# A change to a kernel

A Trainium2 kernel in Tile for eight cores. Each change is traced through the code before it is run; then its result is given, and at the end why.

## The reference

~~~python
import jax, jax.numpy as jnp
from jax import lax
import numpy as np
D_MODEL = 1024
BATCH = 1
SEQ = 1024
DEPTH = 1
GRID_W = 64
D_MIX = D_MODEL
D_ATTN = D_MIX // 2
D_FOUR = D_MIX - D_ATTN
N_HEADS_A = 8
HEAD_DIM = D_ATTN // N_HEADS_A
WIN_H = 8
WIN_W = 16
N_FOUR_GROUPS = 8
FOUR_GROUP_DIM = D_FOUR // N_FOUR_GROUPS
D_PROJ = 3 * D_ATTN + D_FOUR
N_EXPERT_GROUPS = 4
EXPERTS_PER_GROUP = 8
N_EXPERTS = N_EXPERT_GROUPS * EXPERTS_PER_GROUP
TOP_K_FINE = 2
D_EXPERT = D_MODEL // 4
RMS_EPS = 1e-6
kernel_name = "hymba_natten_fnet_hiermoe_encoder"
def rmsnorm(x, g):
    xf = x.astype(jnp.float32)
    y = xf * lax.rsqrt(jnp.mean(xf * xf, axis=-1, keepdims=True) + RMS_EPS)
    return (y * g.astype(jnp.float32)).astype(x.dtype)
def neighbourhood_attention(q, k, v, rpb):
    b, t, h, dh = q.shape
    rows = t // GRID_W
    kh = min(WIN_H, rows)
    q = q.reshape(b, rows, GRID_W, h, dh)
    k = k.reshape(b, rows, GRID_W, h, dh)
    v = v.reshape(b, rows, GRID_W, h, dh)
    cols = jnp.arange(GRID_W)
    col_start = jnp.clip(cols - WIN_W // 2, 0, GRID_W - WIN_W)
    col_idx = col_start[:, None] + jnp.arange(WIN_W)[None, :]
    dc = col_idx - cols[:, None] + (WIN_W - 1)
    scale = HEAD_DIM ** -0.5
    def row_block(r):
        rs = jnp.clip(r - kh // 2, 0, rows - kh)
        k_rows = lax.dynamic_slice_in_dim(k, rs, kh, axis=1)
        v_rows = lax.dynamic_slice_in_dim(v, rs, kh, axis=1)
        k_win = k_rows[:, :, col_idx]
        v_win = v_rows[:, :, col_idx]
        q_row = lax.dynamic_index_in_dim(q, r, axis=1, keepdims=False)
        s = jnp.einsum('bchd,bicjhd->bhcij', q_row, k_win).astype(jnp.float32) * scale
        dr = rs + jnp.arange(kh) - r + (WIN_H - 1)
        bias = rpb[:, dr[None, :, None], dc[:, None, :]]
        s = s + bias.astype(jnp.float32)[None]
        p = jax.nn.softmax(s.reshape(b, h, GRID_W, kh * WIN_W), axis=-1)
        p = p.reshape(b, h, GRID_W, kh, WIN_W).astype(v.dtype)
        return jnp.einsum('bhcij,bicjhd->bchd', p, v_win)
    o = lax.map(row_block, jnp.arange(rows))
    return jnp.moveaxis(o, 0, 1).reshape(b, t, h * dh)
def fourier_mix(u, w_four, b_four):
    b, t, _ = u.shape
    ug = u.reshape(b, t, N_FOUR_GROUPS, FOUR_GROUP_DIM).astype(jnp.float32)
    f = jnp.fft.fft2(ug, axes=(1, 3), norm="ortho").real
    y = jnp.einsum('btgc,gcd->btgd', f, w_four.astype(jnp.float32)).reshape(b, t, D_FOUR)
    return (y + b_four.astype(jnp.float32)).astype(u.dtype)
def hybrid_mixer(xn, w_in, rpb, w_four, b_four, g_attn_out, g_four_out, w_out):
    b, t, _ = xn.shape
    proj = xn @ w_in
    q, k, v, u = jnp.split(proj, [D_ATTN, 2 * D_ATTN, 3 * D_ATTN], axis=-1)
    q = q.reshape(b, t, N_HEADS_A, HEAD_DIM)
    k = k.reshape(b, t, N_HEADS_A, HEAD_DIM)
    v = v.reshape(b, t, N_HEADS_A, HEAD_DIM)
    o_a = neighbourhood_attention(q, k, v, rpb)
    o_f = fourier_mix(u, w_four, b_four)
    merged = jnp.concatenate([rmsnorm(o_a, g_attn_out), rmsnorm(o_f, g_four_out)], axis=-1)
    return merged @ w_out
def hierarchical_moe(x, w_rc, b_rc, w_rf, b_rf, w_gate, w_up, w_down):
    b, t, d = x.shape
    n = b * t
    xt = x.reshape(n, d)
    coarse = (xt @ w_rc).astype(jnp.float32) + b_rc.astype(jnp.float32)
    coarse_p = jax.nn.softmax(coarse, axis=-1)
    g_w, g_idx = lax.top_k(coarse_p, 1)
    fine = ((xt @ w_rf).astype(jnp.float32) + b_rf.astype(jnp.float32))
    fine = fine.reshape(n, N_EXPERT_GROUPS, EXPERTS_PER_GROUP)
    fine_sel = jnp.take_along_axis(fine, g_idx[:, :, None], axis=1)[:, 0]
    f_val, f_idx = lax.top_k(fine_sel, TOP_K_FINE)
    f_w = jax.nn.softmax(f_val, axis=-1) * g_w
    expert_id = g_idx * EXPERTS_PER_GROUP + f_idx
    combine = jnp.sum(jax.nn.one_hot(expert_id, N_EXPERTS, dtype=jnp.float32)
                      * f_w[..., None], axis=1)
    y = jnp.zeros((n, d), jnp.float32)
    for e in range(N_EXPERTS):
        hdn = jax.nn.silu(xt @ w_gate[e]) * (xt @ w_up[e])
        y = y + combine[:, e:e + 1] * (hdn @ w_down[e]).astype(jnp.float32)
    return y.astype(x.dtype).reshape(b, t, d)
def setup_float32(seed: int = 0) -> dict:
    key = jax.random.key(0)
    ks = jax.random.split(key, 18)
    f32 = jnp.float32
    nrm = lambda k, shape, s: jax.random.normal(k, shape, f32) * s
    gain = lambda k, shape: 1.0 + 0.05 * jax.random.normal(k, shape, f32)
    return {
        "x": jax.random.normal(ks[0], (BATCH, SEQ, D_MODEL), f32),
        "norm_mix": gain(ks[1], (DEPTH, D_MODEL)),
        "w_in": nrm(ks[2], (DEPTH, D_MODEL, D_PROJ), D_MODEL ** -0.5),
        "rpb": nrm(ks[3], (DEPTH, N_HEADS_A, 2 * WIN_H - 1, 2 * WIN_W - 1), 0.5),
        "w_four": nrm(ks[4], (DEPTH, N_FOUR_GROUPS, FOUR_GROUP_DIM, FOUR_GROUP_DIM), FOUR_GROUP_DIM ** -0.5),
        "b_four": nrm(ks[5], (DEPTH, D_FOUR), 0.02),
        "g_attn_out": gain(ks[6], (DEPTH, D_ATTN)),
        "g_four_out": gain(ks[7], (DEPTH, D_FOUR)),
        "w_out": nrm(ks[8], (DEPTH, D_MIX, D_MODEL), D_MIX ** -0.5),
        "norm_moe": gain(ks[9], (DEPTH, D_MODEL)),
        "w_router_coarse": nrm(ks[10], (DEPTH, D_MODEL, N_EXPERT_GROUPS), D_MODEL ** -0.5),
        "b_router_coarse": nrm(ks[11], (DEPTH, N_EXPERT_GROUPS), 0.01),
        "w_router_fine": nrm(ks[12], (DEPTH, D_MODEL, N_EXPERTS), D_MODEL ** -0.5),
        "b_router_fine": nrm(ks[13], (DEPTH, N_EXPERTS), 0.01),
        "w_gate": nrm(ks[14], (DEPTH, N_EXPERTS, D_MODEL, D_EXPERT), D_MODEL ** -0.5),
        "w_up": nrm(ks[15], (DEPTH, N_EXPERTS, D_MODEL, D_EXPERT), D_MODEL ** -0.5),
        "w_down": nrm(ks[16], (DEPTH, N_EXPERTS, D_EXPERT, D_MODEL), D_EXPERT ** -0.5),
        "norm_final": gain(ks[17], (D_MODEL,)),
    }
def reference_float32(x, norm_mix, w_in, rpb, w_four, b_four, g_attn_out, g_four_out, w_out,
              norm_moe, w_router_coarse, b_router_coarse, w_router_fine, b_router_fine,
              w_gate, w_up, w_down, norm_final):
    h = x
    for layer in range(DEPTH):
        xn = rmsnorm(h, norm_mix[layer])
        h = h + hybrid_mixer(xn, w_in[layer], rpb[layer], w_four[layer], b_four[layer],
                             g_attn_out[layer], g_four_out[layer], w_out[layer])
        hn = rmsnorm(h, norm_moe[layer])
        h = h + hierarchical_moe(hn, w_router_coarse[layer], b_router_coarse[layer],
                                 w_router_fine[layer], b_router_fine[layer],
                                 w_gate[layer], w_up[layer], w_down[layer])
    return rmsnorm(h, norm_final)
_drawn_inputs = setup_float32
def setup_float32(seed=0):
    import zlib
    import numpy as np
    out = dict(_drawn_inputs(seed))
    spreads = {}
    factors = {'b_router_coarse': 13.188, 'b_router_fine': 4.128}
    for name, (base, spread) in spreads.items():
        noise = np.random.default_rng([zlib.crc32(name.encode()), seed]).standard_normal(out[name].shape)
        drawn = base * np.exp(spread * noise) if base else spread * noise
        out[name] = __import__('jax').numpy.asarray(drawn.astype(out[name].dtype))
    for name, factor in factors.items():
        out[name] = (out[name] * factor).astype(out[name].dtype)
    return out
def setup_inputs():
    return {k: jnp.asarray(v).astype(jnp.bfloat16) for k, v in setup_float32(0).items()}
def reference(**inputs):
    out = reference_float32(**{k: v.astype(jnp.float32) for k, v in inputs.items()})
    return jax.tree.map(lambda v: v.astype(jnp.bfloat16), out)
~~~

## The kernel

This version passes the check below. Parts that the changes do not touch are left out, as marked.

~~~python
import contextlib
import numpy as np
import ml_dtypes
import concourse.bass as bass
import concourse.tile as tile
from concourse import mybir
from concourse.libnrt import (
    TRN2_NUM_CORES_PER_NODE,
    PhysicalAddress,
    get_dma_mask_from_physical,
    logical_to_physical_core_id,
)
F32 = mybir.dt.float32
BF = mybir.dt.bfloat16
U32 = mybir.dt.uint32
OP = mybir.AluOpType
AF = mybir.ActivationFunctionType
AX = mybir.AxisListType
CORES = ("core_a", "core_b", "hbm")
GROUPS = [list(range(8))]
EPS = 1e-6
CAPS = (48, 32, 32)
BUF = (0, 0, 1, 2)
ROOM = 128
NEG = -1.0e30
def input_shard_spec():
    return {
        "rpb": (None, CORES, None, None),
        "w_four": (None, CORES, None, None),
        "b_four": (None, CORES),
        "w_gate": (None, CORES, None, None),
        "w_up": (None, CORES, None, None),
        "w_down": (None, CORES, None, None),
    }
def _consts():
# ... lines 36 to 44 left out
    slots = np.tile(np.arange(1, 129)[None, :], (128, 1))
# ... lines 46 to 53 left out
    ch[:64, 64:] = np.sin(ang) / 8
    alt = np.zeros((128, 1024))
    alt[0] = np.where(np.arange(1024) % 2 == 0, 1.0, -1.0) / 32
    alt[1] = 1.0
    tw = np.zeros((128, 8, 4, 9))
    tw[..., 0] = p[:, None, None]
    tw[..., 1] = 128.0 * np.arange(8)[None, :, None] - 4096.0
    tw[..., 4] = 1.0
    for e in range(4):
        tw[:, :, e, 8] = CAPS[BUF[e]] * np.arange(8)[None, :] - 4096.0
    early = np.concatenate([ident, ones, flip, mask, ch], axis=1).astype(bf)
    eye = np.eye(64)
    fold = np.block([[eye, eye], [eye, -eye]])
    late = np.concatenate([alt, upper, slots, tw.reshape(128, -1), fold], axis=1).astype(bf)
    t = np.arange(512)
    k = np.arange(513)
    ang = 2 * np.pi * ((t[:, None] * k[None]) % 1024) / 1024
    dft = np.stack([np.cos(ang) / 32, -np.sin(ang) / 32])
    dft = dft.reshape(2, 4, 128, 513).transpose(2, 0, 1, 3).reshape(128, -1).astype(bf)
    io = np.zeros((128, 2), np.float32)
# ... lines 74 to 76 left out
def _route(phys, logical, node_id):
    dst = logical_to_physical_core_id(logical - logical % 8, node_id, trn_type="TRN2")
    return dst, get_dma_mask_from_physical(phys, dst)
def _routes_alike():
    return all(
        logical_to_physical_core_id(g, 0, trn_type="TRN2") == logical_to_physical_core_id(g, 1, trn_type="TRN2")
        for g in range(TRN2_NUM_CORES_PER_NODE)
    )
def _gather_on_first(tc, cc, pieces):
    n = TRN2_NUM_CORES_PER_NODE if _routes_alike() else 4 * TRN2_NUM_CORES_PER_NODE
    total = sum(
        bin(_route(logical_to_physical_core_id(r, 0, trn_type="TRN2"), r, 0)[1]).count("1") for r in range(1, 8)
    )
    for arm in tc.SwitchCoreId([mybir.EngineType.Pool], n=n):
# ... lines 91 to 93 left out
        for o_, i_, sem in pieces:
            if rank == 0:
                cc.wait_inc(sem, total, acquire=[o_])
            else:
                cc.remote_dma(o_[:, rank, :], i_, remote_sem=sem, pid=pa.pnc, routing_id=pa.rid, dma_engine_mask=mask)
def kernel(tc, ins, outs):
    nc = tc.nc
    early_np, late_np, dft_np, io_np = _consts()
    cd = [nc.inline_tensor(a, name=n) for a, n in
          ((early_np, "early"), (late_np, "late"), (dft_np, "dft"), (io_np, "iotas"))]
    E = mybir.EngineType
    with contextlib.ExitStack() as st:
        st.enter_context(tc.manual_schedule(engines={E.PE, E.DVE, E.Activation, E.SP, E.Pool}))
        _body(tc, nc, ins, outs[0], st, cd)
def _body(tc, nc, ins, out, st, cd):
    V, S, G, T, SY = nc.vector, nc.scalar, nc.gpsimd, nc.tensor, nc.sync
    early_d, late_d, dft_d, io_d = cd
    sb = st.enter_context(tc.tile_pool(name="sb", bufs=1))
    wk = st.enter_context(tc.tile_pool(name="wk", bufs=2))
    ps = st.enter_context(tc.tile_pool(name="ps", bufs=5, space=bass.MemoryType.PSUM))
    pt = st.enter_context(tc.tile_pool(name="pt", bufs=2, space=bass.MemoryType.PSUM))
    pw = st.enter_context(tc.tile_pool(name="pw", bufs=1, space=bass.MemoryType.PSUM))
    dr = st.enter_context(tc.tile_pool(name="dr", bufs=1, space=bass.MemoryType.DRAM))
    def mm():
        return ps.tile([128, 512], F32, name="mm", tag="mm")
    def tp():
        return pt.tile([128, 1024], BF, name="tp", tag="tp")
    idle = pw.tile([128, 512], F32, name="idle")
    def warm(n):
        for _ in range(n):
            T.matmul(idle[:], lhsT=early[:, 0:128], rhs=early[:, 0:512], start=True, stop=True)
    def after(ins_, dep):
        tc.add_manual_dep(ins_.ins, dep.ins.name,
                          mybir.DependencyInfo(mybir.DependencyClass.Sync, mybir.DependencyReason.DATA),
                          reason="paced load")
    early = sb.tile([128, early_d.shape[1]], BF, name="earlyt")
    xa = sb.tile([128, 8, 1024], BF, name="xa", tag="xa")
    wi = sb.tile([128, 8, 4, 64], BF, name="wi")
    gmix = sb.tile([128, 8], BF, name="gmix")
    x2 = ins["x"][0]
    def load_x(q, i):
        q.dma_start(out=xa[:, i, :], in_=x2[i * 128 : (i + 1) * 128, :])
    S.dma_start(out=early[:], in_=early_d[:, :])
    load_x(SY, 0)
    S.dma_start(out=gmix[:], in_=ins["norm_mix"][0, :].rearrange("(p k) -> p k", k=8))
# ... lines 139 to 151 left out
    zero = sb.tile([128, 1024], BF, name="zero")
    rp = sb.tile([15, 160], BF, name="rp")
    G.memset(rp[:], 0.0)
    G.dma_start(out=rp[:, 64:95], in_=ins["rpb"][0, 0])
    half = sb.tile([128, 8], F32, name="half")
    G.memset(half[:], -0.5)
    rp_d = dr.tile([15, 160], BF, name="rp_d")
    bt = sb.tile([64, 15, 64], BF, name="bt")
    full = rp_d[:, :]
    toep = bass.AP(tensor=full.tensor, offset=full.offset + 16, ap=[[1, 64], [160, 15], [1, 64]])
    wf = sb.tile([64, 64], BF, name="wf")
    G.dma_start(out=wf[:], in_=ins["w_four"][0, 0])
    ab2 = sb.tile([2, 64], BF, name="ab2")
    G.dma_start(out=ab2[1:2, :], in_=ins["b_four"][:, :])
    wr = sb.tile([128, 8, 40], BF, name="wr")
    G.memset(wr[:], 0.0)
    br = sb.tile([128, 40], BF, name="br")
    G.memset(br[:], NEG)
    G.memset(zero[:], 0.0)
    xe = {e: sb.tile([128, 1024], BF, name=f"xe{e}") for e in range(1, 4)}
    G.dma_start(out=rp_d[:, :], in_=rp[:])
    G.memset(xe[1][:], 0.0)
    G.memset(xe[2][:], 0.0)
    G.dma_start(out=bt[:], in_=toep)
    dft = sb.tile([128, 2, 4, 513], BF, name="dftt", tag="dftt")
    dft_load = SY.dma_start(out=dft[:].rearrange("p a i k -> p (a i) k"),
                            in_=dft_d[:, :].rearrange("p (i k) -> p i k", k=513))
    late = sb.tile([128, late_d.shape[1]], BF, name="latet")
    SY.dma_start(out=late[:], in_=late_d[:, :])
    ga = sb.tile([128, 2, 4], BF, name="ga")
    SY.dma_start(out=ga[:, 0, :], in_=ins["g_attn_out"][0, :].rearrange("(p k) -> p k", k=4))
    SY.dma_start(out=ga[:, 1, :], in_=ins["g_four_out"][0, :].rearrange("(p k) -> p k", k=4))
    wo = sb.tile([128, 2, 4, 1024], BF, name="wo")
    for a in (1, 0):
        SY.dma_start(out=wo[:, a], in_=ins["w_out"][0, a * 512 : a * 512 + 512, :].rearrange("(p k) d -> p k d", k=4))
    alt, upper, slots = late[:, 0:1024], late[:, 1024:1152], late[:, 1152:1280]
    tw = late[:, 1280:1568].rearrange("p (r e c) -> p r e c", r=8, e=4)
    fold = late[:, 1568:1696]
    xo = sb.tile([128, 1024], BF, name="xo")
    SY.dma_start(out=xo[:], in_=ins["x"][0, bass.ds(pid * 128, 128), :])
    gmoe = sb.tile([128, 1024], BF, name="gmoe")
    SY.dma_start(out=gmoe[:], in_=ins["norm_moe"][0:1, :].to_broadcast([128, 1024]))
    SY.dma_start(out=wr[:, :, 0:4], in_=ins["w_router_coarse"][0].rearrange("(k p) c -> p k c", k=8))
    SY.dma_start(out=wr[:, :, 8:40], in_=ins["w_router_fine"][0].rearrange("(k p) c -> p k c", k=8))
    SY.dma_start(out=br[:, 0:4], in_=ins["b_router_coarse"][0:1, :].to_broadcast([128, 4]))
    SY.dma_start(out=br[:, 8:40], in_=ins["b_router_fine"][0:1, :].to_broadcast([128, 32]))
    io = sb.tile([128, 2], F32, name="io")
    SY.dma_start(out=io[:], in_=io_d[:, :])
    gfin = sb.tile([128, 1024], BF, name="gfin")
    wgu = sb.tile([128, 4, 8, 2, 256], BF, name="wgu")
    wd = sb.tile([128, 4, 2, 1024], BF, name="wd")
    hg_d = dr.tile([1024, 1024], BF, name="hg_d")
    y_d = [nc.dram_tensor(f"y_back{s}", [8 * c, 1024], BF) for s, c in enumerate(CAPS)]
    def load_gate(e, dep):
        a = SY.dma_start(out=wgu[:, e, :, 0, :], in_=ins["w_gate"][0, e].rearrange("(p k) f -> p k f", k=8))
        if dep is not None:
            after(a, dep)
    def load_up(e, dep=None):
        a = SY.dma_start(out=wgu[:, e, :, 1, :], in_=ins["w_up"][0, e].rearrange("(p k) f -> p k f", k=8))
        if dep is not None:
            after(a, dep)
    def load_down(e):
        SY.dma_start(out=wd[:, e], in_=ins["w_down"][0, e].rearrange("(p k) d -> p k d", k=2))
    load_gate(0, None)
    load_up(0)
    load_down(0)
    oi = sb.tile([128, 7, 8, 16], mybir.dt.int32, name="oi")
    of_ = sb.tile([128, 896], F32, name="of_")
    gmf = sb.tile([128, 8], F32, name="gmf")
    V.tensor_copy(out=gmf[:], in_=gmix[:])
# ... lines 222 to 224 left out
    mx = sb.tile([128, 128], BF, name="mx")
    my = sb.tile([128, 128], BF, name="my")
    xT = sb.tile([128, 8, 1024], BF, name="xT", tag="xT")
    ss = sb.tile([128, 8], F32, name="ss")
    ws = sb.tile([128, 8, 256], BF, name="ws", tag="ws")
    rstd = sb.tile([128, 8], F32, name="rstd")
    rb = sb.tile([128, 1024], F32, name="rb", tag="rb")
    qT = sb.tile([64, 1024], BF, name="qT", tag="qT")
    kT = sb.tile([64, 1024], BF, name="kT", tag="kT")
    vu = sb.tile([128, 1024], BF, name="vu", tag="vu")
    ur = sb.tile([128, 1025], BF, name="ur")
    G.memset(ur[:, 0:1], 0.0)
    ve = sb.tile([128, 8, 64], BF, name="ve")
    vo = sb.tile([128, 8, 64], BF, name="vo")
    ms = sb.tile([128, 8], F32, name="ms")
    def transpose_x(i):
        t = tp()
        for k in range(8):
            T.transpose(t[:, k * 128 : (k + 1) * 128], xa[:, i, bass.ds(k, 128, step=8)], ident)
        V.tensor_copy(out=xT[:, :, i * 128 : (i + 1) * 128], in_=t[:].rearrange("p (k t) -> p k t", k=8))
        junk = wk.tile([128, 1024], BF, name="junk", tag="junk")
        S.activation(junk[:], xa[:, i, :], AF.Square, accum_out=ss[:, i : i + 1])
    def mean_square(h):
        c4 = slice(4 * h, 4 * h + 4)
        V.tensor_scalar(ms[:, c4], ss[:, c4], 1.0 / 1024, EPS, op0=OP.mult, op1=OP.add)
        G.tensor_tensor(rstd[:, c4], ms[:, c4], half[:, 0:4], op=OP.pow)
    dgs = {}
    def row_diag(h):
        for i in range(4):
            dg = sb.tile([128, 128], BF, name="dg", tag=f"dg{4 * h + i}")
            rc = rstd[:, 4 * h + i : 4 * h + i + 1]
            if h == 0:
                V.tensor_scalar(dg[:], ident, rc, None, op0=OP.mult)
            else:
                S.activation(dg[:], ident, AF.Copy, scale=rc)
            dgs[h, i] = dg
    def row_scale(h):
        hs = slice(512 * h, 512 * h + 512)
        pr = mm()
        for i in range(4):
            T.matmul(pr[:, i * 128 : (i + 1) * 128], lhsT=ones, rhs=dgs[h, i][:], start=True, stop=True)
        S.copy(out=rb[:, hs], in_=pr[:])
    def project(h, c0):
        p_ = mm()
        hs = slice(512 * h, 512 * h + 512)
        for k in range(8):
            T.matmul(p_[:], lhsT=ws[:, k, c0 : c0 + 128], rhs=xT[:, k, hs], start=k == 0, stop=k == 7)
        return p_
    def put_qk(h, pq):
        hs = slice(512 * h, 512 * h + 512)
        V.tensor_tensor(qT[:, hs], pq[0:64, :], rb[0:64, hs], op=OP.mult)
        V.scalar_tensor_tensor(kT[:, hs], pq[64:128, :], 0.125, rb[64:128, hs], op0=OP.mult, op1=OP.mult)
    def put_vu(h, pv):
        hs = slice(512 * h, 512 * h + 512)
        V.tensor_tensor(vu[:, hs], pv[:], rb[:, hs], op=OP.mult)
        one = vu[64:128, 512 * h + 511 : 512 * h + 512]
        back = bass.AP(tensor=one.tensor, offset=one.offset, ap=[list(one.ap[0]), [-1, 512]])
        G.tensor_copy(out=ur[64:128, 513 - 512 * h : 1025 - 512 * h], in_=back)
    def v_tiles(dst, first, n, shift):
        p1 = mm()
        for i in range(n):
            T.matmul(p1[:, i * 64 : (i + 1) * 64],
                     lhsT=vu[0:64, shift + (first + i) * 128 : shift + (first + i + 1) * 128],
                     rhs=ident[0:64, 0:64], start=True, stop=True)
        S.copy(out=dst[:, first : first + n], in_=p1[:, 0 : n * 64].rearrange("p (i c) -> p i c", i=n))
    gaf = sb.tile([128, 8], F32, name="gaf")
    tb = sb.tile([128, 16, 64], BF, name="tb", tag="tb")
    tm = sb.tile([128, 8, 64], BF, name="tm")
    fs = sb.tile([128, 8, 64], BF, name="fs")
    fr = sb.tile([128, 8, 64], BF, name="fr")
    os_ = sb.tile([128, 8, 64], BF, name="os_")
    orr = sb.tile([128, 8, 64], BF, name="orr")
    abt = sb.tile([128, 4, 128], BF, name="abt")
    fo = {}
    f1 = sb.tile([128, 513], BF, name="f1")
    G.memset(f1[64:128, 512:513], 0.0)
    f2 = sb.tile([128, 512], BF, name="f2")
    def fourier_in():
        pa = mm()
        for i in range(4):
            T.matmul(pa[:, i * 128 : (i + 1) * 128], lhsT=vu[64:128, i * 128 : (i + 1) * 128],
                     rhs=mx[64:128, :], start=True, stop=False)
            T.matmul(pa[:, i * 128 : (i + 1) * 128], lhsT=ur[64:128, i * 128 : (i + 1) * 128],
                     rhs=my[64:128, :], start=False, stop=True)
        S.copy(out=abt[:], in_=pa[:].rearrange("p (i c) -> p i c", i=4))
        p5 = mm()
        T.matmul(p5[0:1, 0:64], lhsT=vu[64:128, 512:513], rhs=mx[64:128, 0:64], start=True, stop=True)
        V.tensor_copy(out=ab2[0:1, :], in_=p5[0:1, 0:64])
# ... lines 313 to 325 left out
        V.tensor_copy(out=f1[0:64, 512:513], in_=p5[0:64, 0:1])
        S.copy(out=f1[:, 0:512], in_=pc[:])
        one = f1[:, 512:513]
        back = bass.AP(tensor=one.tensor, offset=one.offset, ap=[list(one.ap[0]), [-1, 512]])
        G.tensor_copy(out=f2[:], in_=back)
    def fourier_out():
        py = mm()
        for j in range(8):
            src = f1[:, j * 128 : (j + 1) * 128] if j < 4 else f2[:, (j - 4) * 128 : (j - 3) * 128]
            T.matmul(py[:, j * 64 : (j + 1) * 64], lhsT=src, rhs=fold[:, 0:64] if j < 4 else fold[:, 64:128],
                     start=True, stop=True)
        f_op = S.copy(out=fs[:], in_=py[:].rearrange("p (i c) -> p i c", i=8))
        send(fr[:], fs[:], cc.sems[0], rearrange="R p S f -> S p R f")
        return f_op
    stash = {}
    def scores(j):
        re, ro = 2 * j, 2 * j + 1
        se, so = min(max(re - 4, 0), 8), min(max(ro - 4, 0), 8)
        sc = mm()
        for h, (r, s0) in enumerate(((re, se), (ro, so))):
            hp = slice(64 * h, 64 * h + 64)
            T.matmul(sc[hp, :], lhsT=qT[:, r * 64 : r * 64 + 64], rhs=kT[:, s0 * 64 : s0 * 64 + 512],
                     start=True, stop=True)
        stash[j] = (sc, se, so)
    def soften(j):
        sc, se, so = stash[j]
        edge = {0: 7, 1: 5, 6: 3, 7: 1}
        bias = tb[:, edge[j] : edge[j] + 8, :] if j in edge else tm[:]
        nm = sb.tile([128, 1], F32, name="nm", tag=f"nm{j % 4}")
        sn = sb.tile([128, 512], F32, name="sn", tag=f"sn{j % 2}")
        V.tensor_tensor_reduce(sn[:], sc[:], bias.rearrange("p b c -> p (b c)"), -1.0, 3.0e38,
                               op0=OP.add, op1=OP.min, accum_out=nm[:])
        pr_ = sb.tile([128, 512], BF, name="prb", tag=f"prb{j % 3}")
        rs = sb.tile([128, 1], F32, name="rs", tag=f"rs{j % 4}")
        S.activation(pr_[:], sn[:], AF.Exp, bias=nm[:], scale=-1.0, accum_out=rs[:])
        stash[j] = (pr_, rs, se, so)
    def weights_t(j):
        pr_, rs, se, so = stash[j]
        t = tp()
        for k in range(4):
            T.transpose(t[:, k * 128 : (k + 1) * 128], pr_[:, k * 128 : (k + 1) * 128], ident)
        pT = wk.tile([128, 512], BF, name="pT", tag="pT")
        if j % 2 == 1:
            S.copy(out=pT[:], in_=t[:, 0:512])
        stash[j] = (t, pT, rs, se, so)
    def weights_copy(j):
        t, pT, rs, se, so = stash[j]
        ri = sb.tile([128, 1], F32, name="ri", tag=f"ri{j % 3}")
        V.reciprocal(out=ri[:], in_=rs[:])
        if j % 2 == 0:
            V.tensor_copy(out=pT[:], in_=t[:, 0:512])
        stash[j] = (pT, ri, se, so)
    def values(j):
        pT, ri, se, so = stash[j]
        po = mm()
        for k in range(4):
            for h, s0 in ((0, se), (1, so)):
                vt = ve[:, s0 // 2 + k] if s0 % 2 == 0 else vo[:, s0 // 2 + k]
                T.matmul(po[64 * h : 64 * h + 64, 0:64], lhsT=pT[:, k * 128 + 64 * h : k * 128 + 64 * h + 64],
                         rhs=vt, start=k == 0, stop=k == 3)
        return V.tensor_scalar(os_[:, j, :], po[:, 0:64], ri[:], None, op0=OP.mult)
    rr = sb.tile([128, 2], F32, name="rr")
    rq = sb.tile([128, 2], F32, name="rq")
    hh = sb.tile([128, 1024], F32, name="hh")
    hb = sb.tile([128, 1024], F32, name="hb", tag="ws")
    hg = sb.tile([128, 1024], BF, name="hg")
    h2 = sb.tile([128, 4], F32, name="h2")
    def out_prep(a, src):
# ... lines 394 to 397 left out
        junk = wk.tile([128, 1024], BF, name="junk", tag="junk")
        S.activation(junk[:, 0:512], flat, AF.Square, accum_out=rr[:, a : a + 1])
        mT = wk.tile([128, 512], BF, name="mT", tag="mT")
# ... lines 401 to 408 left out
        return mT
    def out_mul(a, mT, dst, base, n):
        p_ = mm()
        ns = slice(n * 512, (n + 1) * 512)
        for k in range(4):
            T.matmul(p_[:], lhsT=mT[:, k * 128 : (k + 1) * 128], rhs=wo[:, a, k, ns], start=k == 0, stop=k == 3)
        V.scalar_tensor_tensor(dst[:, ns], p_[:], rq[:, a : a + 1], base[:, ns], op0=OP.mult, op1=OP.add)
        return ns
    cm = tc.collective(replica_groups=GROUPS, shared_outs=[fr[:], orr[:]], sems=2)
    cc = cm.__enter__()
    def send(o_, i_, sem, **pat):
        inc = cc.remote_dma_broadcast_einops(o_, i_, remote_sem=sem, **pat)
        cc.wait_inc(sem, inc, acquire=[o_])
    for i in range(4):
        transpose_x(i)
    mean_square(0)
    for k in range(8):
        w_op = V.tensor_scalar(ws[:, k, :], wi[:, k].rearrange("p b c -> p (b c)"), gmf[:, k : k + 1], None,
                               op0=OP.mult)
        if k == 7:
            after(dft_load, w_op)
    V.tensor_copy(out=mx[64:128, :], in_=pm[64:128, 0:128])
    V.tensor_copy(out=my[64:128, 0:64], in_=pm[64:128, 0:64])
    V.tensor_scalar(my[64:128, 64:128], pm[64:128, 64:128], -1.0, None, op0=OP.mult)
    row_diag(0)
    V.tensor_tensor(bt[:], bt[:], mask[0:64].unsqueeze(1).to_broadcast([64, 15, 64]), op=OP.add)
    pq0 = project(0, 0)
    pv0 = project(0, 128)
    for i in range(4, 8):
        transpose_x(i)
        if i == 4:
            row_scale(0)
    mean_square(1)
    halves_ = [slice(64 * h, 64 * h + 64) for h in range(2)]
    for b0, nb in ((0, 8), (8, 7)):
        pf = pt.tile([128, 512], F32, name="pf", tag="tp")
        for hp in halves_:
            T.matmul(pf[hp, 0 : nb * 64], lhsT=flip[0:64, 0:64], rhs=bt[:, b0 : b0 + nb, :], start=True, stop=True)
        for h, hp in enumerate(halves_):
            S.copy(out=tb[hp, b0 + h : b0 + h + nb, :], in_=pf[hp, 0 : nb * 64].rearrange("p (b c) -> p b c", c=64))
    put_qk(0, pq0)
    put_vu(0, pv0)
    row_diag(1)
    pq1 = project(1, 0)
    for h, hp in enumerate(halves_):
        G.tensor_copy(out=tm[hp, :, :], in_=tb[hp, 3 + h : 11 + h, :])
    scores(0)
    row_scale(1)
    soften(0)
    scores(1)
# ... lines 459 to 463 left out
    G.tensor_copy(out=gaf[:], in_=ga[:].rearrange("p a k -> p (a k)"))
    for step in range(9):
# ... lines 466 to 480 left out
        if step >= 1:
            o_op = values(step - 1)
        if 2 <= step <= 5:
            fourier_mid(step - 2)
        if step == 6:
            fourier_out()
    send(orr[:], os_[:], cc.sems[1], rearrange="R p S f -> S p R f")
    cm.__exit__(None, None, None)
    load_gate(1, o_op)
    load_up(1)
    load_down(1)
    for i in range(3):
        SY.dma_start(out=y_d[0][i * 128 : i * 128 + 128, :], in_=zero[:])
    G.memset(xe[3][:], 0.0)
    for b, (j0, c) in enumerate(zip((0, 3, 5), CAPS)):
        G.iota(oi[:, j0 : j0 + c // 16], pattern=[[16, c // 16], [c, 8], [1, 16]], base=1 + 128 * j0, channel_multiplier=0)
    G.tensor_copy(out=of_[:], in_=oi[:].rearrange("p a b c -> p (a b c)"))
    warm(5)
    hi = sb.tile([128, 1024], BF, name="hi", tag="vu")
    lo = sb.tile([128, 1024], BF, name="lo", tag="tb")
    w5s = sb.tile([128, 8, 5], F32, name="w5s")
    w5 = sb.tile([128, 8, 5], F32, name="w5")
    flags = sb.tile([128, 8], F32, name="flags")
    hgs = sb.tile([128, 8, 1024], BF, name="hgs", tag="xT")
    cm = tc.collective(replica_groups=GROUPS, shared_outs=[hgs[:], hg_d[:, :], w5[:], flags[:]], sems=6)
    cc = cm.__enter__()
# ... lines 507 to 511 left out
    for n in range(2):
        ns = out_mul(0, m0, hh, hb, n)
        V.tensor_tensor(hg[:, ns], hh[:, ns], gmoe[:, ns], op=OP.mult)
        send(hgs[:, :, ns], hg[:, ns], cc.sems[n], repeat="R p f -> S p R f")
        junk = wk.tile([128, 1024], BF, name="junk", tag="junk")
# ... lines 517 to 522 left out
    G.tensor_copy(out=hi[:], in_=hh[:])
    G.tensor_tensor(lo[:], hh[:], hi[:], op=OP.subtract)
    hT = sb.tile([128, 1024], BF, name="hT", tag="kT")
    for n in range(2):
        ns = slice(n * 512, (n + 1) * 512)
# ... lines 528 to 533 left out
    pre = sb.tile([128, 1], F32, name="pre")
# ... lines 535 to 538 left out
    lg = sb.tile([128, 40], F32, name="lg")
    V.scalar_tensor_tensor(lg[:], pl[:, 0:40], h2[:, 3:4], br[:], op0=OP.mult, op1=OP.add)
    sm = sb.tile([128, 16], F32, name="sm")
    fm = sb.tile([128, 4, 8], F32, name="fm")
    fe = sb.tile([128, 32], F32, name="fe")
    f8 = sb.tile([128, 8], F32, name="f8")
    V.tensor_copy(out=w5s[:, :, 4:5], in_=h2[:, 3:4].unsqueeze(1).to_broadcast([128, 8, 1]))
# ... lines 546 to 552 left out
    V.max(out=f8[:], in_=fmf)
    V.reciprocal(out=sm[:, 12:13], in_=sm[:, 1:2])
# ... lines 555 to 557 left out
    V.reciprocal(out=sm[:, 13:14], in_=sm[:, 3:4])
    V.tensor_scalar(w5s[:, :, 0:4], fe[:].rearrange("p (s e) -> p s e", s=8), sm[:, 13:14], sm[:, 12:13],
                    op0=OP.mult, op1=OP.mult)
    send(w5[:], w5s[:], cc.sems[2], rearrange="R p S f -> S p R f")
    for n, ns in enumerate((slice(0, 512), slice(512, 1024))):
        send(hg_d[:, ns], hg[:, ns], cc.sems[4 + n], repeat="R p f -> S (R p) f")
    yq = sb.tile([128, 7, 1024], BF, name="yq", tag="xa")
    oh = sb.tile([128, 32, 128], BF, name="oh", tag="dftt")
    ig = sb.tile([128, 4], U32, name="ig")
    isc = sb.tile([128, 4], U32, name="isc")
    sv = sb.tile([128, 4, 2], F32, name="sv")
    sl = sb.tile([128, 4, 9], F32, name="sl")
    far = sb.tile([128, 32], F32, name="far")
    pos = sb.tile([128, 32], F32, name="pos")
    tws = sb.tile([128, 8, 4, 9], BF, name="tws")
    w4 = w5[:, :, 0:4]
    rb5 = w5[:, :, 4:5].to_broadcast([128, 8, 4])
    mb = sb.tile([128, 8, 4], BF, name="mb")
    mbf = mb[:].rearrange("p r e -> p (r e)")
    px, ex, hx = {}, {}, {}
    def one_hot(e):
        for r in range(8):
            c = r * 4 + e
            V.tensor_scalar(oh[:, c, :], slots, pos[:, c : c + 1], None, op0=OP.is_equal)
    def slot_mm(e):
        px[e] = mm()
        for r in range(8):
            T.matmul(px[e][:, 0:9], lhsT=oh[:, r * 4 + e, :], rhs=tws[:, r, e, :], start=r == 0, stop=r == 7)
    def fetch(e):
        V.tensor_copy(out=sl[:, e], in_=px[e][:, 0:9])
        if e == 0:
            return
        V.scalar_tensor_tensor(ig[:, e : e + 1], sl[:, e, 0:1], 4096.0, sl[:, e, 1:2], op0=OP.add, op1=OP.add)
        G.indirect_dma_start(
            out=xe[e][:], out_offset=None, in_=hg_d[:, :],
            in_offset=bass.IndirectOffsetOnAxis(ap=ig[:, e : e + 1], axis=0),
            bounds_check=1023, oob_is_err=False,
        )
    def slot_data(e0):
        es = slice(e0, e0 + 2)
        op = V.scalar_tensor_tensor(isc[:, es], sl[:, es, 7], 4096.0, sl[:, es, 8], op0=OP.add, op1=OP.add)
        V.tensor_tensor(sv[:, es, 1], sl[:, es, 5], sl[:, es, 6], op=OP.add)
        V.tensor_tensor(sv[:, es, 0], sl[:, es, 2], sl[:, es, 3], op=OP.add)
        V.tensor_tensor(sv[:, es, 0], sv[:, es, 0], sv[:, es, 1], op=OP.mult)
        return op
    def place(pl_, m):
        T.matmul(pl_[:, 0:32], lhsT=upper, rhs=m.rearrange("p r e -> p (r e)"), start=True, stop=False)
        o3 = pl_[:, 0:32].rearrange("p (r e) -> p r e", e=4)
        T.matmul(o3[:, :, 1:2], lhsT=ones, rhs=m[:, :, 0:1], start=False, stop=True)
    V.tensor_scalar(mb[:], w4, 0.0, None, op0=OP.is_gt)
    pp_ = mm()
    T.matmul(pp_[:, 0:32], lhsT=upper, rhs=mbf, start=True, stop=False)
    for s in range(1, 8):
        T.matmul(pp_[:, 4 * s : 32], lhsT=ones, rhs=mbf[:, 0 : 32 - 4 * s], start=False, stop=s == 7)
    pb = mm()
    place(pb, mb)
    warm(3)
    S.copy(out=tws[:], in_=tw)
    S.copy(out=tws[:, :, :, 2], in_=w4)
    S.copy(out=tws[:, :, :, 5], in_=rb5)
    load_gate(2, V.scalar_tensor_tensor(pos[:], pp_[:, 0:32], 1.0, mbf, op0=OP.add, op1=OP.mult))
    one_hot(0)
    one_act = sb.tile([128, 8, 128], F32, name="one_act", tag="ws")
    npos = sb.tile([128, 32], F32, name="npos")
    S.activation(npos[:], pos[:], AF.Copy, scale=-1.0)
    for r in range(8):
        S.activation(one_act[:, r, :], slots, AF.Abs, bias=npos[:, r * 4 + 3 : r * 4 + 4])
# ... lines 625 to 629 left out
    for es, c in ((slice(0, 2), CAPS[0]), (slice(2, 4), CAPS[1])):
# ... lines 631 to 643 left out
    ex[0] = wk.tile([128, 1024], BF, name="xeT", tag="xeT")
    S.copy(out=ex[0][:, 0:512], in_=g2[0][:])
    V.tensor_copy(out=ex[0][:, 512:1024], in_=g2[1][:])
# ... lines 647 to 649 left out
    def gather_t(e):
        t = tp()
        for k in range(8):
            T.transpose(t[:, k * 128 : (k + 1) * 128], xe[e][:, bass.ds(k, 128, step=8)], ident)
        xeT = wk.tile([128, 1024], BF, name="xeT", tag="xeT")
        V.tensor_copy(out=xeT[:], in_=t[:])
        ex[e] = xeT
    def gate_up(e):
        pg = mm()
        for k in range(8):
            T.matmul(pg[:], lhsT=ex[e][:, k * 128 : (k + 1) * 128],
                     rhs=wgu[:, e, k].rearrange("p a f -> p (a f)"), start=k == 0, stop=k == 7)
        hx[e] = pg
    def glu(e):
        pg = hx[e]
        sg = wk.tile([128, 256], F32, name="sg", tag="sg")
        S.activation(sg[:], pg[:, 0:256], AF.Silu, scale=sv[:, e, 1:2])
        hd = wk.tile([128, 256], BF, name="hd", tag="hd")
        V.scalar_tensor_tensor(hd[:], pg[:, 256:512], sv[:, e, 0:1], sg[:], op0=OP.mult, op1=OP.mult)
        hx[e] = hd
    def hidden_t(e):
        hd = hx[e]
        t2 = tp()
        for k in range(2):
            T.transpose(t2[:, k * 128 : (k + 1) * 128], hd[:, bass.ds(k, 128, step=2)], ident)
        hdT = wk.tile([128, 256], BF, name="hdT", tag="hdT")
        V.tensor_copy(out=hdT[:], in_=t2[:, 0:256])
        hx[e] = hdT
    def down(e):
        hdT = hx[e]
        ye = wk.tile([128, 1024], BF, name="ye", tag="ye")
        for n in range(2):
            py_ = mm()
            for k in range(2):
                T.matmul(py_[:], lhsT=hdT[:, k * 128 : (k + 1) * 128],
                         rhs=wd[:, e, k, n * 512 : (n + 1) * 512], start=k == 0, stop=k == 1)
            if n == 0:
                V.tensor_copy(out=ye[:, 0:512], in_=py_[:])
            else:
                S.copy(out=ye[:, 512:1024], in_=py_[:])
        G.indirect_dma_start(
            out=y_d[BUF[e]][:, :], out_offset=bass.IndirectOffsetOnAxis(ap=isc[:, e : e + 1], axis=0),
            in_=ye[:], in_offset=None, bounds_check=8 * CAPS[BUF[e]] - 1, oob_is_err=False,
        )
    def give_back(b):
        j0, nj = (0, 3, 5)[b], CAPS[b] // 16
        for n, ns in enumerate(halves):
            send(yq[:, j0 : j0 + nj, ns], y_d[b][:, ns].rearrange("(a p) f -> a p f", p=16), cc.sems[2 * b + n],
                 rearrange="R (S j) p f -> S (R p) j f")
    halves = [slice(n * 512, (n + 1) * 512) for n in range(2)]
    gate_up(0)
    glu(0)
    slot_mm(3)
    fetch(3)
    hidden_t(0)
    load_up(2, slot_data(2))
    load_down(2)
    for b in (1, 2):
        for i in range(2):
            SY.dma_start(out=y_d[b][i * 128 : i * 128 + 128, :], in_=zero[:])
    load_gate(3, None)
    load_up(3)
    load_down(3)
    SY.dma_start(out=gfin[:], in_=ins["norm_final"][:].unsqueeze(0).to_broadcast([128, 1024]))
    gather_t(1)
    bad = sb.tile([128, 32], F32, name="bad")
    badr = sb.tile([128, 1], BF, name="badr")
    flag = sb.tile([128, 1], F32, name="flag")
    mo = sb.tile([128, 8, 4], BF, name="mo")
    mof = mo[:].rearrange("p r e -> p (r e)")
    V.scalar_tensor_tensor(bad[:], far[:], 1.0 / 4096, mbf, op0=OP.mult, op1=OP.mult)
    V.scalar_tensor_tensor(bad[:], pos[:], ROOM + 0.5, bad[:], op0=OP.is_gt, op1=OP.max)
    V.tensor_reduce(badr[:], bad[:], axis=AX.X, op=OP.max)
    V.tensor_scalar(mo[:], w5s[:, :, 0:4], 0.0, None, op0=OP.is_gt)
    down(0)
    pbad = mm()
# ... lines 726 to 728 left out
    gather_t(2)
    gate_up(1)
    V.tensor_copy(out=flag[:], in_=pbad[:, 0:1])
    send(flags[:], flag[:], cc.sems[3], repeat="R p f -> S p (R f)")
    cm.__exit__(None, None, None)
    og = sb.tile([128, 8, 1024], BF, name="og", tag="xT")
    yf_d = dr.tile([1024, 1024], BF, name="yf_d")
    yr_d = dr.tile([1024, 1024], BF, name="yr_d")
    wb_d = dr.tile([1024, 8], F32, name="wb_d")
    cm = tc.collective(replica_groups=GROUPS, shared_outs=[yq[:], og[:], yr_d[:, :]], sems=11)
    cc = cm.__enter__()
    dv = sb.tile([128, 32], F32, name="dv")
    dd = sb.tile([128, 4], F32, name="dd")
    base = of_[:, 0:1]
    mo3 = mo[:]
    dv3 = dv[:].rearrange("p (r e) -> p r e", e=4)
    po3 = po_[:, 0:32].rearrange("p (r e) -> p r e", e=4)
    for es, c, j0, st_ in ((slice(0, 2), CAPS[0], 0, 0), (slice(2, 4), CAPS[1], 384, 256)):
        V.scalar_tensor_tensor(mo3[:, :, es], po3[:, :, es], float(c), mo3[:, :, es], op0=OP.is_lt, op1=OP.mult)
        first = bass.AP(tensor=base.tensor, offset=base.offset + j0, ap=[list(base.ap[0]), [16, 8], [st_, 2]])
        V.tensor_tensor(dv3[:, :, es], po3[:, :, es], first, op=OP.add)
    V.tensor_tensor(dv[:], dv[:], mof, op=OP.mult)
    V.tensor_reduce(dd[:, 0:1], dv[:], axis=AX.X, op=OP.max)
    V.tensor_reduce(dd[:, 1:2], dv[:], axis=AX.X, op=OP.add)
    V.tensor_tensor(dd[:, 2:3], dd[:, 1:2], dd[:, 0:1], op=OP.subtract)
    sel = sb.tile([128, 896], BF, name="sel")
    selT = sb.tile([128, 896], BF, name="selT")
# ... lines 756 to 770 left out
    S.copy(out=selT[:], in_=t[:, 0:896])
    give_back(0)
    fmax = sb.tile([128, 1], F32, name="fmax")
    fint = sb.tile([128, 1], mybir.dt.int32, name="fint")
    hidden_t(3)
    V.tensor_reduce(fmax[:], flags[:], axis=AX.X, op=OP.max)
    V.tensor_copy(out=fint[:], in_=fmax[:])
# ... lines 778 to 780 left out
    wb8 = sb.tile([128, 8, 8], F32, name="wb8")
    wbt = sb.tile([128, 8], F32, name="wbt")
    lost = nc.values_load(fint[0:1, 0:1], min_val=0, max_val=128)
    with tc.If(lost > 0):
        V.memset(wb8[:], 0.0)
        V.tensor_tensor(wb8[:, :, 0:4], w4, bad[:].rearrange("p (r e) -> p r e", e=4), op=OP.mult)
        V.tensor_copy(out=wb8[:, :, 4:5], in_=w5[:, :, 4:5])
        SY.dma_start(out=wb_d[:, :].rearrange("(r p) f -> p r f", p=128), in_=wb8[:])
        with tc.For_i(0, 8) as blk:
# ... lines 790 to 794 left out
            xbT = wk.tile([128, 1024], BF, name="xeT", tag="xeT")
            V.tensor_copy(out=xbT[:], in_=t[:])
            pyf = [mm() for _ in range(2)]
            for e in range(4):
# ... lines 799 to 802 left out
                sg = wk.tile([128, 256], F32, name="sg", tag="sg")
                S.activation(sg[:], pg[:, 0:256], AF.Silu, scale=wbt[:, 4:5])
                V.tensor_scalar(sg[:], sg[:], wbt[:, 4:5], wbt[:, e : e + 1], op0=OP.mult, op1=OP.mult)
                hd = wk.tile([128, 256], BF, name="hd", tag="hd")
# ... lines 807 to 810 left out
                hdT = wk.tile([128, 256], BF, name="hdT", tag="hdT")
# ... lines 812 to 817 left out
            ye = wk.tile([128, 1024], BF, name="ye", tag="ye")
# ... lines 819 to 825 left out
        V.tensor_copy(out=hi[:], in_=hh[:])
        V.tensor_tensor(lo[:], hh[:], hi[:], op=OP.subtract)
    quarters = [slice(n * 256, (n + 1) * 256) for n in (0, 2, 1, 3)]
    h3 = sb.tile([128, 8], F32, name="h3")
    zg = sb.tile([128, 1024], F32, name="zg", tag="rb")
    pz = [mm() for _ in range(2)]
    for n, ns in enumerate(halves):
        T.matmul(pz[n][:], lhsT=ident, rhs=hi[:, ns], start=True, stop=False)
        T.matmul(pz[n][:], lhsT=ident, rhs=lo[:, ns], start=False, stop=False)
    warm(4)
    for b in range(3):
        for n, ns in enumerate(halves):
            for j in range(*((0, 3), (3, 5), (5, 7))[b]):
                T.matmul(pz[n][:], lhsT=selT[:, j * 128 : (j + 1) * 128], rhs=yq[:, j, ns], start=False, stop=j == 6)
    for n, ns in enumerate(halves):
        junk = wk.tile([128, 1024], BF, name="junk", tag="junk")
        S.activation(junk[:, 0:512], pz[n][:], AF.Square, accum_out=h3[:, n : n + 1])
        V.tensor_tensor(zg[:, ns], pz[n][:], gfin[:, ns], op=OP.mult)
        if n == 0:
            V.tensor_scalar(h3[:, 4:5], h3[:, 0:1], 1.0 / 1024, EPS, op0=OP.mult, op1=OP.add)
        else:
            V.scalar_tensor_tensor(h3[:, 4:5], h3[:, 1:2], 1.0 / 1024, h3[:, 4:5], op0=OP.mult, op1=OP.add)
    G.tensor_tensor(h3[:, 5:6], h3[:, 4:5], half[:, 0:1], op=OP.pow)
    of = sb.tile([128, 1024], BF, name="of", tag="qT")
# ... lines 850 to 858 left out
        SY.dma_start(out=ot[:, 0, :], in_=of[:])
# ... lines 860 to 862 left out
~~~

## The check

Each version is built for the chip and then run in the instruction-level simulator with its race detector on. The run must end, and the outputs must be finite and agree with the reference within bounds. A version can fail by a data race, a semaphore race, a deadlock, NaN or inf, wrong values, a read of memory that it has not written, or a refusal by the build. The simulator fills memory that was never written with NaN and refuses most reads of bytes that still belong to an earlier tile. Tile gives a tile its slot at its first write; tiles of one tag take their slots in the order in which the code first writes them, while other ready work may be reordered; a deadlock over slots is found when the kernel is built.

## Change 1, to the kernel above

~~~diff
--- before.py
+++ after.py
@@ -19,7 +19,10 @@
 CORES = ("core_a", "core_b", "hbm")
 GROUPS = [list(range(8))]
 EPS = 1e-6
-CAPS = (48, 32, 32)
+ROWS = ((14, 3), (12, 2), (12, 2))
+PIECE = (0, 3, 5)
+CAPS = tuple(p * n for p, n in ROWS)
+FIRST = (0, 8 * CAPS[0], 8 * (CAPS[0] + CAPS[1]))
 BUF = (0, 0, 1, 2)
 ROOM = 128
 NEG = -1.0e30
@@ -210,12 +213,16 @@
         a = SY.dma_start(out=wgu[:, e, :, 1, :], in_=ins["w_up"][0, e].rearrange("(p k) f -> p k f", k=8))
         if dep is not None:
             after(a, dep)
-    def load_down(e):
-        SY.dma_start(out=wd[:, e], in_=ins["w_down"][0, e].rearrange("(p k) d -> p k d", k=2))
+    def load_down(e, dep=None):
+        a = SY.dma_start(out=wd[:, e], in_=ins["w_down"][0, e].rearrange("(p k) d -> p k d", k=2))
+        if dep is not None:
+            after(a, dep)
     load_gate(0, None)
     load_up(0)
     load_down(0)
-    oi = sb.tile([128, 7, 8, 16], mybir.dt.int32, name="oi")
+    load_gate(1, None)
+    load_up(1)
+    oi = sb.tile([128, 7, 128], mybir.dt.int32, name="oi")
     of_ = sb.tile([128, 896], F32, name="of_")
     gmf = sb.tile([128, 8], F32, name="gmf")
     V.tensor_copy(out=gmf[:], in_=gmix[:])
@@ -242,6 +249,7 @@
         for k in range(8):
             T.transpose(t[:, k * 128 : (k + 1) * 128], xa[:, i, bass.ds(k, 128, step=8)], ident)
         V.tensor_copy(out=xT[:, :, i * 128 : (i + 1) * 128], in_=t[:].rearrange("p (k t) -> p k t", k=8))
+    def square_x(i):
         junk = wk.tile([128, 1024], BF, name="junk", tag="junk")
         S.activation(junk[:], xa[:, i, :], AF.Square, accum_out=ss[:, i : i + 1])
     def mean_square(h):
@@ -421,6 +429,7 @@
         cc.wait_inc(sem, inc, acquire=[o_])
     for i in range(4):
         transpose_x(i)
+        square_x(i)
     mean_square(0)
     for k in range(8):
         w_op = V.tensor_scalar(ws[:, k, :], wi[:, k].rearrange("p b c -> p (b c)"), gmf[:, k : k + 1], None,
@@ -431,14 +440,18 @@
     V.tensor_copy(out=my[64:128, 0:64], in_=pm[64:128, 0:64])
     V.tensor_scalar(my[64:128, 64:128], pm[64:128, 64:128], -1.0, None, op0=OP.mult)
     row_diag(0)
+    pq0 = project(0, 0)
+    for i in range(4, 8):
+        square_x(i)
+    transpose_x(4)
+    transpose_x(5)
     V.tensor_tensor(bt[:], bt[:], mask[0:64].unsqueeze(1).to_broadcast([64, 15, 64]), op=OP.add)
-    pq0 = project(0, 0)
     pv0 = project(0, 128)
-    for i in range(4, 8):
-        transpose_x(i)
-        if i == 4:
-            row_scale(0)
+    row_scale(0)
+    transpose_x(6)
     mean_square(1)
+    transpose_x(7)
+    row_diag(1)
     halves_ = [slice(64 * h, 64 * h + 64) for h in range(2)]
     for b0, nb in ((0, 8), (8, 7)):
         pf = pt.tile([128, 512], F32, name="pf", tag="tp")
@@ -448,7 +461,6 @@
             S.copy(out=tb[hp, b0 + h : b0 + h + nb, :], in_=pf[hp, 0 : nb * 64].rearrange("p (b c) -> p b c", c=64))
     put_qk(0, pq0)
     put_vu(0, pv0)
-    row_diag(1)
     pq1 = project(1, 0)
     for h, hp in enumerate(halves_):
         G.tensor_copy(out=tm[hp, :, :], in_=tb[hp, 3 + h : 11 + h, :])
@@ -486,15 +498,20 @@
             fourier_out()
     send(orr[:], os_[:], cc.sems[1], rearrange="R p S f -> S p R f")
     cm.__exit__(None, None, None)
-    load_gate(1, o_op)
-    load_up(1)
-    load_down(1)
-    for i in range(3):
-        SY.dma_start(out=y_d[0][i * 128 : i * 128 + 128, :], in_=zero[:])
+    load_down(1, o_op)
+    def clear(b):
+        p, nj = ROWS[b]
+        for i in range(nj):
+            SY.dma_start(out=y_d[b][i * 8 * p : (i + 1) * 8 * p, :], in_=zero[0 : 8 * p, :])
+    clear(0)
+    load_gate(2, None)
+    load_up(2)
     G.memset(xe[3][:], 0.0)
-    for b, (j0, c) in enumerate(zip((0, 3, 5), CAPS)):
-        G.iota(oi[:, j0 : j0 + c // 16], pattern=[[16, c // 16], [c, 8], [1, 16]], base=1 + 128 * j0, channel_multiplier=0)
-    G.tensor_copy(out=of_[:], in_=oi[:].rearrange("p a b c -> p (a b c)"))
+    G.memset(oi[:], -1)
+    for (p, nj), j0, c, f0 in zip(ROWS, PIECE, CAPS, FIRST):
+        G.iota(oi[:, j0 : j0 + nj, 0 : 8 * p].rearrange("q a (b c) -> q a b c", b=8),
+               pattern=[[p, nj], [c, 8], [1, p]], base=1 + f0, channel_multiplier=0)
+    G.tensor_copy(out=of_[:], in_=oi[:].rearrange("p a b -> p (a b)"))
     warm(5)
     hi = sb.tile([128, 1024], BF, name="hi", tag="vu")
     lo = sb.tile([128, 1024], BF, name="lo", tag="tb")
@@ -615,7 +632,7 @@
     S.copy(out=tws[:], in_=tw)
     S.copy(out=tws[:, :, :, 2], in_=w4)
     S.copy(out=tws[:, :, :, 5], in_=rb5)
-    load_gate(2, V.scalar_tensor_tensor(pos[:], pp_[:, 0:32], 1.0, mbf, op0=OP.add, op1=OP.mult))
+    load_gate(3, V.scalar_tensor_tensor(pos[:], pp_[:, 0:32], 1.0, mbf, op0=OP.add, op1=OP.mult))
     one_hot(0)
     one_act = sb.tile([128, 8, 128], F32, name="one_act", tag="ws")
     npos = sb.tile([128, 32], F32, name="npos")
@@ -692,24 +709,21 @@
             in_=ye[:], in_offset=None, bounds_check=8 * CAPS[BUF[e]] - 1, oob_is_err=False,
         )
     def give_back(b):
-        j0, nj = (0, 3, 5)[b], CAPS[b] // 16
+        (p, nj), j0 = ROWS[b], PIECE[b]
         for n, ns in enumerate(halves):
-            send(yq[:, j0 : j0 + nj, ns], y_d[b][:, ns].rearrange("(a p) f -> a p f", p=16), cc.sems[2 * b + n],
-                 rearrange="R (S j) p f -> S (R p) j f")
+            send(yq[0 : 8 * p, j0 : j0 + nj, ns], y_d[b][:, ns].rearrange("(a p) f -> a p f", p=p),
+                 cc.sems[2 * b + n], rearrange="R (S j) p f -> S (R p) j f")
     halves = [slice(n * 512, (n + 1) * 512) for n in range(2)]
     gate_up(0)
     glu(0)
     slot_mm(3)
     fetch(3)
     hidden_t(0)
-    load_up(2, slot_data(2))
-    load_down(2)
-    for b in (1, 2):
-        for i in range(2):
-            SY.dma_start(out=y_d[b][i * 128 : i * 128 + 128, :], in_=zero[:])
-    load_gate(3, None)
+    load_down(2, slot_data(2))
     load_up(3)
+    clear(1)
     load_down(3)
+    clear(2)
     SY.dma_start(out=gfin[:], in_=ins["norm_final"][:].unsqueeze(0).to_broadcast([128, 1024]))
     gather_t(1)
     bad = sb.tile([128, 32], F32, name="bad")
@@ -722,12 +736,12 @@
     V.tensor_reduce(badr[:], bad[:], axis=AX.X, op=OP.max)
     V.tensor_scalar(mo[:], w5s[:, :, 0:4], 0.0, None, op0=OP.is_gt)
     down(0)
+    gather_t(2)
+    gate_up(1)
     pbad = mm()
     T.matmul(pbad[:, 0:1], lhsT=ones, rhs=badr[:], start=True, stop=True)
     po_ = mm()
     place(po_, mo)
-    gather_t(2)
-    gate_up(1)
     V.tensor_copy(out=flag[:], in_=pbad[:, 0:1])
     send(flags[:], flag[:], cc.sems[3], repeat="R p f -> S p (R f)")
     cm.__exit__(None, None, None)
@@ -743,9 +757,10 @@
     mo3 = mo[:]
     dv3 = dv[:].rearrange("p (r e) -> p r e", e=4)
     po3 = po_[:, 0:32].rearrange("p (r e) -> p r e", e=4)
-    for es, c, j0, st_ in ((slice(0, 2), CAPS[0], 0, 0), (slice(2, 4), CAPS[1], 384, 256)):
-        V.scalar_tensor_tensor(mo3[:, :, es], po3[:, :, es], float(c), mo3[:, :, es], op0=OP.is_lt, op1=OP.mult)
-        first = bass.AP(tensor=base.tensor, offset=base.offset + j0, ap=[list(base.ap[0]), [16, 8], [st_, 2]])
+    for es, b, st_ in ((slice(0, 2), 0, 0), (slice(2, 4), 1, 256)):
+        V.scalar_tensor_tensor(mo3[:, :, es], po3[:, :, es], float(CAPS[b]), mo3[:, :, es], op0=OP.is_lt, op1=OP.mult)
+        first = bass.AP(tensor=base.tensor, offset=base.offset + 128 * PIECE[b],
+                        ap=[list(base.ap[0]), [ROWS[b][0], 8], [st_, 2]])
         V.tensor_tensor(dv3[:, :, es], po3[:, :, es], first, op=OP.add)
     V.tensor_tensor(dv[:], dv[:], mof, op=OP.mult)
     V.tensor_reduce(dd[:, 0:1], dv[:], axis=AX.X, op=OP.max)
@@ -835,8 +850,10 @@
     warm(4)
     for b in range(3):
         for n, ns in enumerate(halves):
-            for j in range(*((0, 3), (3, 5), (5, 7))[b]):
-                T.matmul(pz[n][:], lhsT=selT[:, j * 128 : (j + 1) * 128], rhs=yq[:, j, ns], start=False, stop=j == 6)
+            p, nj = ROWS[b]
+            for j in range(PIECE[b], PIECE[b] + nj):
+                T.matmul(pz[n][:], lhsT=selT[0 : 8 * p, j * 128 : (j + 1) * 128], rhs=yq[0 : 8 * p, j, ns],
+                         start=False, stop=j == 6)
     for n, ns in enumerate(halves):
         junk = wk.tile([128, 1024], BF, name="junk", tag="junk")
         S.activation(junk[:, 0:512], pz[n][:], AF.Square, accum_out=h3[:, n : n + 1])
~~~

### Trace

1. The hunks in order:
 - Constants: `ROWS`, `PIECE`, and derived `CAPS` = (42, 24, 24) in place of (48, 32, 32); `FIRST` = (0, 336, 528).
 - `load_down` gains `dep`; expert 1's gate and up loads move to the start; `oi` becomes `[128, 7, 128]`.
 - `transpose_x` is split from `square_x`; the prologue is reordered (tags `tp`, `mm`, `junk`).
 - `row_diag(1)` moves before the `pf` loop.
 - `clear(b)` replaces the zeroing loops of `y_d`; expert 2's gate and up loads come earlier; `oi` gets a memset of -1 and a new iota.
 - `load_gate(3, ...)` takes the place of `load_gate(2, ...)`.
 - `give_back` uses `yq[0 : 8 * p]`; the later weight loads and clears are rearranged.
 - `gather_t(2)` and `gate_up(1)` precede `pbad` and `po_`.
 - `first` takes step `ROWS[b][0]`.
 - The last matmuls contract over `8 * p` partitions.

2. Weight loads. `wgu[:, e]` and `wd[:, e]` are separate regions for each expert, each written once, and `gate_up(e)` follows in program order, so Tile orders the read. The new `after(a, dep)` in `load_down` names `o_op`, the last `values`, and later the op returned by `slot_data(2)`; both are created before the load. Neither depends on a load queued behind it on SY: `values` needs the score path, and `slot_data` needs the routing path. No cycle appears there.

3. Prologue. Is any value read before it is written? `square_x(4..7)` fills `ss[:, 4:8]` before `mean_square(1)`. `row_diag(1)` reads `rstd[:, 4:8]` after the Pool `pow`, and `row_scale(1)` still comes later.

 Slots of `tp` (2 buffers): x4, x5, x6, x7, then two `pf`. Each is released by a VectorE copy, or by ScalarE copies for `pf`. The x6 transpose waits for the VectorE copy of x4, which precedes the `bt` add in the VectorE queue. `transpose_x(7)` waits for the copy of x5, also ahead.

 ScalarE runs the squares, the `rb` copy, `row_diag(1)`, then the `tb` copies. `row_diag(1)` waits on `pow`, which waits on VectorE's `mean_square(1)`, which needs only the squares. No ring is formed. `mm` holds `pq0`, `pv0` and `pr` out of 5.

4. Clears. `y_d[0]` has 8*42 = 336 rows; `clear(0)` writes 3 pieces of 112, rows 0..335. `y_d[1]` and `y_d[2]` have 192 rows; two pieces of 96 each cover them. `zero[0:112]` lies inside 128 partitions. The clears of buffers 1 and 2 stand before the scatters of experts 2 and 3 in program order. Every row is written before `give_back`.

5. New `oi`. Size 7*128 int32 equals the old 7*8*16, so no space changes. For b=0, `oi[:, 0:3, 0:112]` splits as 8 by 14, and the iota gives 1 + 14a + 42b + c. For buffer 1, base 337, 96 columns, 12a + 24b + c. Columns 112..127 or 96..127 hold -1 from the memset, also on Pool. Could -1 match a token's number? Numbers are at least 1, and a missing one is 0, so it cannot. Memset and iota touch the same partitions, and Tile tracks the write-after-write.

6. Return path indices. `give_back` sends `(a p)` rows with a = (S j): core S receives rows S*42 + 14j + i into partition R*14 + i, piece j. The token number is `po3` + `first`, where `first` reads `of_[128*PIECE[b] + p*R]` = 1 + f0 + c*R for j=0. For buffer 2 the added 256 gives 640 = 128*5. So the reader expects a token of owner S at position q in exactly row S*42 + q of the expert core's buffer (S*24 + q for the others).

7. Is the writer's row the same number? It is formed by `isc` = `sl[..., 7] + 4096.0 + sl[..., 8]`. Column 8 comes from `tw[:, :, e, 8] = CAPS[BUF[e]] * np.arange(8)[None, :] - 4096.0`, and `tw` is packed into `late` with `.astype(bf)`, then copied into `tws`, also BF. A bf16 number carries 8 significant bits, so between 2048 and 4096 the spacing is 16. Before: 48r and 32r are multiples of 16, so all entries were exact; column 1, 128r - 4096, is exact as well. Now:
 - r=0: -4096, exact, base 0.
 - r=1, c=42: -4054 lies between -4064 and -4048 and rounds to -4048, base 48 instead of 42.
 - r=2: -4012 rounds to -4016, base 80 instead of 84.
 - r=3: -3970 rounds to -3968, base 128 instead of 126.
 - r=7: -3802 rounds to -3808, base 288 instead of 294.
 - c=24, r=1: -4072 is a tie between -4080 and -4064, and goes to the even one, -4064, base 32 instead of 24.
 
 The matmul multiplies by a one-hot and accumulates in fp32, so nothing restores the lost units.

8. Does something printed mend it? `tws` columns 2 and 5 are overwritten in printed lines; column 8 is not. Lines 625 to 629, 631 to 643 and part of `_consts` are left out; the diff does not touch them, and `isc` still uses the column with the printed constant. On the printed code, owner 1's first row for experts 0 and 1 lands at 48 while the reader takes row 42, which holds a cleared zero. Owner 1's positions above 5 are read six rows off, so tokens receive other tokens' expert outputs. For owner 2, base 80 places four rows inside owner 1's range 42..83. All bases stay inside `bounds_check` (288 + 41 = 329 < 336), and no row is unwritten, so the values remain finite.

9. Remaining: `selT[0 : 8 * p, ...]` and `yq[0 : 8 * p, j, ns]` both start at partition 0 with 112 or 96 rows, a legal contraction. Partitions 112..127 of `yq` are not sent and not read in the printed combine. Stop still falls at j == 6.

10. The reorder after `down(0)`. `mm` order is now py, py, pg(1), pbad, `po_`: five tiles for five slots, the first two freed by copies to `ye`. `gather_t(2)` needs `xe[2]`, whose fetch is earlier on Pool. `xeT` of expert 2 reuses expert 0's slot after `gate_up(0)`. No ring. Smaller caps send more tokens to the `lost` path, which uses the same `float(CAPS[b])` on the return side and cannot see a shifted row.

11. Weighing: ordering, slots, shapes and coverage close. What remains is certain on every schedule: the scatter base in column 8 is rounded to a multiple of 16 while the gather side uses exact 42 and 24. Most owners then combine wrong or zero expert rows. The forecast is finite but wrong output, subject only to left-out lines not rewriting column 8.

Verdict before the run: it gives wrong values (chance of passing: 6 in 100).

### Result

The version gave wrong values.

~~~text
AssertionError: relative error 1.692325e-01 > 2e-2
assert 0.1692325073430908 < 0.02
~~~

## Trying a fix

Step 7 found this fault: column 8's scatter bases round in bf16. The message's relative error 0.1692325073430908, against the limit 0.02, is the output distance left by shifted rows. A repair needs a smaller bias: exact in bf16, yet beyond every `bounds_check` for an empty slot.

~~~diff
--- before.py
+++ after.py
@@ -64,5 +64,5 @@
     tw[..., 4] = 1.0
     for e in range(4):
-        tw[:, :, e, 8] = CAPS[BUF[e]] * np.arange(8)[None, :] - 4096.0
+        tw[:, :, e, 8] = CAPS[BUF[e]] * np.arange(8)[None, :] - 8.0 * CAPS[0]
     early = np.concatenate([ident, ones, flip, mask, ch], axis=1).astype(bf)
     eye = np.eye(64)
@@ -613,5 +613,5 @@
     def slot_data(e0):
         es = slice(e0, e0 + 2)
-        op = V.scalar_tensor_tensor(isc[:, es], sl[:, es, 7], 4096.0, sl[:, es, 8], op0=OP.add, op1=OP.add)
+        op = V.scalar_tensor_tensor(isc[:, es], sl[:, es, 7], 8.0 * CAPS[0], sl[:, es, 8], op0=OP.add, op1=OP.add)
         V.tensor_tensor(sv[:, es, 1], sl[:, es, 5], sl[:, es, 6], op=OP.add)
         V.tensor_tensor(sv[:, es, 0], sl[:, es, 2], sl[:, es, 3], op=OP.add)
~~~

With bias 336 the entries are 42r - 336 = -2 * 21(8 - r) and 24r - 336 = 8 * 3(r - 14). Their integer factors stay at or below 168, so bf16 holds them exactly. The bias cancels for a filled slot. An empty slot gives 336, above the bounds 335 and 191, and is skipped. Shapes, slots and ordering are unchanged. The risk is a left-out line that reads column 8 with 4096, or a second fault in the left-out return arithmetic. Chance of passing: 90 in 100.

The patched version passed the check.

The pass confirms that exact bases restore the rows (not run on a chip). The patch cures the fault and adds no order. It keeps all of change 1 and gives up only margin: an empty slot's 336 clears bound 335 by one. One wording is false: "beyond every `bounds_check`". `fetch` has `bounds_check=1023`; only the two scatter bounds apply to `isc`. The lines that fill column 7 are left out, so the pass does not prove them right for every routing of tokens.

## Why change 1 failed

The deciding rule is the bf16 format, applied by the code's own casts: `late` is packed with `.astype(bf)`, and `tws` is BF. Before the change, caps 48 and 32 kept every base a multiple of 16, the spacing between 2048 and 4096, which protected these lines. The constant is rounded on the host, so a chip would scatter to the same wrong rows (not run).

The trace in hindsight. The forecast was right and by the real cause. Step 7 decided it: its bases 48, 80, 128, 288 and the tie to 32 all recount correctly, as do step 8's four overlapping rows and 329 < 336.

Step 10 is loose: that the `lost` path "uses the same `float(CAPS[b])`" is not shown by the printed branch, which weights `w4` by `bad`, built from `pos` and from `far`, whose own lines are left out; `float(CAPS[b])` masks `mo3` for the return.

Step 5's match against -1 and step 8's untouched column 8 rested on left-out lines. The patched version, which edits only the offset in column 8 and in `slot_data`, settles the second. Its pass leaves the reordering, the `oi` layout and the shorter contractions unfaulted by this check.

To carry over. When a change alters a constant that feeds an index through a bf16 table, recompute every entry at the spacing of its magnitude, offset included: for r from 0 to 7, 42r - 4096 rounds to a multiple of 16, while 42r alone, or 42r - 336, is exact.
